# A change to a kernel

A Trainium2 kernel in Tile for eight cores. Each change is traced through the code before it is run; then its result is given, and at the end why.

## The inputs

From the reference program:

~~~python
D_MODEL = 1024
BATCH = 1
SEQ = 1024
DEPTH = 1
ATT_HEADS = 16
ATT_KV_HEADS = 4
ATT_GROUP = ATT_HEADS // ATT_KV_HEADS
ATT_HEAD_DIM = 64
WINDOW = 128
DN_HEADS = 8
DN_HEAD_DIM = 128
CONV_K = 4
CHUNK = 64
D_FF = 4 * D_MODEL
ATT_Q_W = ATT_HEADS * ATT_HEAD_DIM
ATT_KV_W = ATT_KV_HEADS * ATT_HEAD_DIM
DN_W = DN_HEADS * DN_HEAD_DIM
IN_SPLITS = (ATT_Q_W, ATT_KV_W, ATT_KV_W, DN_W, DN_W, DN_W, DN_W, DN_HEADS, DN_HEADS, D_MODEL, D_MODEL)
D_IN = ATT_Q_W + 2 * ATT_KV_W + 4 * DN_W + 2 * DN_HEADS + 2 * D_MODEL
ALPHA = (2 * DEPTH) ** 0.25
BETA_INIT = (8 * DEPTH) ** -0.25
LN_EPS = 1e-5
RMS_EPS = 1e-6
ADA_SCALE = 0.2
kernel_name = "hybrid_swa_sink_gdn_parallel_deepnorm_adaln"
_drawn_inputs = setup_float32
def setup_float32(seed: int = 0) -> dict:
    key = jax.random.key(0)
    ks = jax.random.split(key, 24)
    nrm = jax.random.normal
    L, D = DEPTH, D_MODEL
    dt = jnp.exp(jax.random.uniform(ks[8], (L, DN_HEADS), minval=np.log(1e-3), maxval=np.log(1e-1)))
    return {
        "x": nrm(ks[0], (BATCH, SEQ, D), jnp.float32),
        "c": nrm(ks[1], (BATCH, D), jnp.float32),
        "w_ada": nrm(ks[2], (L, D, 6 * D), jnp.float32) * (ADA_SCALE * D ** -0.5),
        "b_ada": nrm(ks[3], (L, 6 * D), jnp.float32) * 0.01,
        "w_in": nrm(ks[4], (L, D, D_IN), jnp.float32) * D ** -0.5,
        "conv_w": nrm(ks[5], (L, CONV_K, 3 * DN_W), jnp.float32) * CONV_K ** -0.5,
        "a_log": jnp.log(jax.random.uniform(ks[6], (L, DN_HEADS), minval=1.0, maxval=16.0)),
        "dt_bias": dt + jnp.log(-jnp.expm1(-dt)),
        "sinks": nrm(ks[7], (L, ATT_HEADS), jnp.float32),
        "dn_norm_w": 1.0 + 0.02 * nrm(ks[9], (L, DN_HEAD_DIM), jnp.float32),
        "w_oa": nrm(ks[10], (L, ATT_Q_W, D), jnp.float32) * ATT_Q_W ** -0.5,
        "w_ob": nrm(ks[11], (L, DN_W, D), jnp.float32) * DN_W ** -0.5,
        "w_out": nrm(ks[12], (L, D, D), jnp.float32) * (BETA_INIT * D ** -0.5),
        "ln1_g": 1.0 + 0.02 * nrm(ks[13], (L, D), jnp.float32),
        "ln1_b": 0.02 * nrm(ks[14], (L, D), jnp.float32),
        "w_ff1": nrm(ks[15], (L, D, D_FF), jnp.float32) * D ** -0.5,
        "b_ff1": 0.02 * nrm(ks[16], (L, D_FF), jnp.float32),
        "w_ff2": nrm(ks[17], (L, D_FF, D), jnp.float32) * (BETA_INIT * D_FF ** -0.5),
        "b_ff2": 0.02 * nrm(ks[18], (L, D), jnp.float32),
        "ln2_g": 1.0 + 0.02 * nrm(ks[19], (L, D), jnp.float32),
        "ln2_b": 0.02 * nrm(ks[20], (L, D), jnp.float32),
    }
def setup_float32(seed=0):
    import zlib
    import numpy as np
    out = dict(_drawn_inputs(seed))
    spreads = {}
    factors = {'b_ada': 4.918,
     'sinks': 200.0,
     'dn_norm_w': 24.949,
     'ln1_b': 2.77,
     'b_ff1': 4.669,
     'b_ff2': 4.067,
     'ln2_g': 22.849,
     'ln2_b': 23.695,
     'w_oa': 4.531,
     'ln1_g': 2.677}
    for name, (base, spread) in spreads.items():
        noise = np.random.default_rng([zlib.crc32(name.encode()), seed]).standard_normal(out[name].shape)
        drawn = base * np.exp(spread * noise) if base else spread * noise
        out[name] = __import__('jax').numpy.asarray(drawn.astype(out[name].dtype))
    for name, factor in factors.items():
        out[name] = (out[name] * factor).astype(out[name].dtype)
    return out
def setup_inputs():
    return {k: jnp.asarray(v).astype(jnp.bfloat16) for k, v in setup_float32(0).items()}
~~~

## The kernel

This version passes the check below. Parts that the changes do not touch are left out, as marked.

~~~python
import numpy as np
import ml_dtypes
from concourse import mybir
from concourse.replica_groups import get_cc_xor_peer_info
import concourse.bass as bass
import concourse.tile as tile
BF = mybir.dt.bfloat16
F32 = mybir.dt.float32
AF = mybir.ActivationFunctionType
ALU = mybir.AluOpType
AX = mybir.AxisListType
G = [list(range(8))]
ALPHA = 2.0 ** 0.25
P = 128
def input_shard_spec():
    a = ("core_a", "core_b", "hbm")
    return {
        "w_ada": (None, a, None),
        "c": (None, a),
        "sinks": (None, a),
        "a_log": (None, a),
        "dt_bias": (None, a),
    }
def _constants():
    i = np.arange(P)[:, None]
    j = np.arange(P)[None, :]
# ... lines 27 to 42 left out
def kernel(tc, ins, outs):
    nc = tc.nc
    pid = nc.partition_id()
    kv = pid // 2
    x, w_in, w_ada = ins["x"][0], ins["w_in"][0], ins["w_ada"][0]
    cst_dram = nc.inline_tensor(_constants(), name="cmats")
    def bc(ap, n):
        return ap.unsqueeze(2).to_broadcast([ap.shape[0], ap.shape[1], n])
    def bcm(ap, n):
        return ap.unsqueeze(1).to_broadcast([ap.shape[0], n, ap.shape[1]])
    def after(a, b, sync=True):
        cls = mybir.DependencyClass.Sync if sync else mybir.DependencyClass.NoSync
        tc.add_manual_dep(a.ins, b.ins.name, mybir.DependencyInfo(cls, mybir.DependencyReason.DATA), reason="order")
    cpool = tc.tile_pool(name="const", bufs=1)
    bpool = tc.tile_pool(name="big", bufs=1)
    ppool = tc.tile_pool(name="psum", bufs=1, space=bass.MemoryType.PSUM)
    with cpool as cp, bpool as bp, ppool as ps:
        def mm():
            return dict(tag="mm", bufs=2)
        def tr():
            return dict(tag="tr", bufs=2)
        def at():
            return dict(tag="at", bufs=2)
        K = 1024
        def big(shape, name, off, dt=BF):
            return bp.tile(list(shape), dt, name=name, offset=int(off * K))
        uT = big([P, 8, 1024], "uT", 0)
        wT = big([P, 8, 512], "wT", 16)
        wA = big([P, 8, P], "wA", 24)
        wB = big([P, 8, 144], "wB", 30)
        xr = [big([P, 2, 1024], f"xr{b}", 33 + 4 * b) for b in range(4)]
        wada = big([P, 6144], "wada", 49)
        dgw = big([P, 12, P], "dgw", 61)
        wg = [big([P, 8, 512], f"wg{i}", off) for i, off in enumerate((80, 88, 49, 112))]
        woa = big([P, 8, 1024], "woa", 64)
        wob = big([P, 8, 1024], "wob", 80)
        cb = cp.tile([P, 1], BF, name="cb")
        pack = cp.tile([P, P], BF, name="pack")
        pack2 = cp.tile([P, P], BF, name="pack2")
        nc.vector.memset(pack[:], 0.0)
        nc.vector.memset(pack2[:], 0.0)
        with tc.manual_schedule(engines={mybir.EngineType.SP}):
# ... lines 85 to 88 left out
            nc.scalar.dma_start(out=pack[0:12, :], in_=cwv[:, bass.ds(pid * P, P)])
            def load_x(j):
                return nc.sync.dma_start(out=xr[j][:], in_=x[j * 256:(j + 1) * 256, :].rearrange("(b p) d -> p b d", p=P))
            load_x(0)
            load_x(1)
            winv = w_in.rearrange("(k p) c -> p k c", p=P)
            T_OFF = {"k": 2560, "q": 1536, "v": 3584, "a": 0}
            T_IDX = {"k": 0, "q": 1, "v": 2, "a": 3}
            def load_T(t):
                i = T_IDX[t]
                return nc.sync.dma_start(out=wT[:, :, i * P:(i + 1) * P], in_=winv[:, :, bass.ds(pid * P + T_OFF[t], P)])
            ident = cp.tile([P, P], BF, name="ident")
            ones = cp.tile([P, P], BF, name="ones")
# ... lines 102 to 105 left out
            mhalf = cp.tile([P, 16], F32, name="mhalf")
            nc.gpsimd.memset(mhalf[:], -0.5)
            cm = cp.tile([P, 1280], BF, name="cm")
            MASK = {l: cm[:, (l - 1) * 64:l * 64] for l in range(2, 6)}
# ... lines 110 to 112 left out
            cth = cp.tile([P, 1], F32, name="cth")
            cact = cp.tile([P, 1], BF, name="cact")
# ... lines 115 to 117 left out
            mod = cp.tile([P, 48], F32, name="mod")
            def mod_partial(t0, t1, nm):
                n = t1 - t0
                pm = ps.tile([P, n], F32, name="pm" + nm, **tr())
                for t in range(t0, t1):
                    nc.tensor.matmul(pm[:, t - t0:t - t0 + 1], lhsT=wada[:, t * P:(t + 1) * P], rhs=cact[:], start=True, stop=True)
                part = cp.tile([P, n], F32, name="modp" + nm)
                return part, nc.vector.tensor_copy(part[:], pm[:])
            def mod_reduce(t0, t1, nm, part):
                gat = cp.tile([P, 8, t1 - t0], F32, name="modg" + nm)
                with tc.collective(replica_groups=G, shared_outs=[gat[:]], sems=1) as cc:
                    inc = cc.remote_dma_broadcast_einops(gat[:], part[:], remote_sem=cc.sems[0], repeat="R p f -> S p R f")
                    cc.wait_inc(cc.sems[0], inc, acquire=[gat[:]])
                return nc.vector.tensor_reduce(mod[:, t0:t1], gat[:].rearrange("p r f -> p f r"), axis=AX.X, op=ALU.add)
            part, part_done = mod_partial(0, 16, "a")
# ... lines 133 to 140 left out
            sml = cp.tile([P, 4], BF, name="sml")
# ... lines 142 to 149 left out
            nc.sync.dma_start(out=pack2[8:16, :], in_=ins["ln1_b"][0].rearrange("(a b) -> a b", b=P))
            nc.sync.dma_start(out=pack2[16:48, :], in_=ins["b_ff1"][0].rearrange("(a b) -> a b", b=P))
            nc.sync.dma_start(out=pack2[48:49, :], in_=ins["dn_norm_w"][:, :])
            nc.sync.dma_start(out=wada[:, 2048:6144], in_=w_ada[:, 2048:6144])
            for i in (0, 1, 3):
                last_load = nc.sync.dma_start(out=wg[i][:], in_=winv[:, :, 5648 + 512 * i:6160 + 512 * i])
        XT = (dict(tag="c0"), dict(tag="c1"), at(), at())
        def x_transposes(hf):
            tiles = []
            for kp in range(4):
                xt = ps.tile([P, 2, 512], BF, name=f"xt{hf}{kp}", **(XT[kp] if hf == 0 or kp > 1 else tr()))
                for b in range(4):
                    for kk in range(2):
                        k = 2 * kp + kk
                        nc.tensor.transpose(xt[:, kk, b * P:(b + 1) * P], xr[2 * hf + b // 2][:, b % 2, k * P:(k + 1) * P], ident[:])
                tiles.append(xt)
            return tiles
        packT = cp.tile([P, 60], F32, name="packT")
        pk = ps.tile([P, P], BF, name="pk", **tr())
# ... lines 169 to 171 left out
        mod1 = cp.tile([P, 8], F32, name="mod1")
        nc.vector.tensor_scalar(mod1[:], in0=packT[:, 20:28], scalar1=1.0, scalar2=None, op0=ALU.add)
        nc.vector.tensor_tensor(mod[:, 0:8], in0=mod[:, 0:8], in1=packT[:, 12:20], op=ALU.add)
        mod_done = nc.vector.tensor_tensor(mod[:, 8:16], in0=mod[:, 8:16], in1=mod1[:], op=ALU.add)
        def u_evac(hf, tiles):
            for k in range(8):
                src = tiles[k // 2][:, k % 2, :]
                dst = uT[:, k, hf * 512:(hf + 1) * 512]
                if k not in (1, 4, 6):
                    last = nc.vector.tensor_scalar(dst, in0=src, scalar1=mod[:, 8 + k:9 + k], scalar2=mod[:, k:k + 1], op0=ALU.mult, op1=ALU.add)
                else:
                    nc.scalar.activation(dst, src, AF.Identity, bias=mod[:, k:k + 1], scale=mod[:, 8 + k:9 + k])
            return last
        u_evac(0, xts)
        u_done = u_evac(1, x_transposes(1))
        def CW(t, j):
            return dgw[:, j * 3 + {"q": 0, "k": 1, "v": 2}[t], :]
        nc.gpsimd.tensor_tensor(out=dgw[:], in0=bcm(ident[:], 12), in1=bc(packT[:, 0:12], P), op=ALU.mult)
        gG = cp.tile([P, 2048], BF, name="gG")
        uTo = cp.tile([P, 8, P], BF, name="uTo")
        gt = {"g1": big([P, 1024], "gtg1", 26), "g2": cp.tile([P, 1024], BF, name="gtg2")}
        gt_rows = []
        obT = cp.tile([P, 8, P], BF, name="obT")
        oaT = cp.tile([P, 8, P], BF, name="oaT")
        with tc.tile_pool(name="ph1", bufs=1) as wp:
            EOFF = {"sqk": 45.5, "sqq": 45.5, "qz": 96, "kT2": 100}
            def w2(name, shape=(P, 8, P)):
                if name in EOFF:
                    return big(shape, name, EOFF[name])
                return wp.tile(list(shape), BF, name=name, tag={"glhs": "gl", "dge": "gl", "Kb": "kb", "vb": "kb", "KbT": "kbt", "ATm": "kbt"}.get(name, name))
            Mbd, Moff, Tf = w2("Mbd"), w2("Moff"), w2("Tf")
            TTb = [[w2(f"TTb{q}{i}", (P, 4, P)) for i in range(2)] for q in range(2)]
            qz = w2("qz", (P, 2, 1024))
            for t in (Mbd, Moff, Tf, qz):
                nc.vector.memset(t[:], 0.0)
            def proj_T(t, hf):
                i = T_IDX[t]
                p = ps.tile([P, 512], F32, name=f"pj{t}{hf}", **mm())
                for k in range(8):
                    nc.tensor.matmul(p[:], lhsT=wT[:, k, i * P:(i + 1) * P], rhs=uT[:, k, hf * 512:(hf + 1) * 512], start=(k == 0), stop=(k == 7))
                return p
            def conv_silu(t):
                slot = {"k": 0, "q": 1, "v": 0}[t]
                xc = big([P, 1027], "xc" + t, 41 + 2.03125 * slot)
                th = big([P, 1024], "th" + t, 33 + 4 * slot, F32)
                h = w2("h" + t, (P, 1024))
                nc.gpsimd.memset(xc[:, 0:3], 0.0)
                for hf in range(2):
                    p = proj_T(t, hf)
                    nc.scalar.activation(xc[:, 3 + hf * 512:3 + (hf + 1) * 512], p[:], AF.Copy)
                    y = ps.tile([P, 512], F32, name=f"y{t}{hf}", **(XT[hf] if t == "k" else mm()))
                    for j in range(4):
                        nc.tensor.matmul(y[:], lhsT=CW(t, j), rhs=xc[:, hf * 512 + j:hf * 512 + j + 512], start=(j == 0), stop=(j == 3))
                    s = slice(hf * 512, (hf + 1) * 512)
                    nc.scalar.activation(th[:, s], y[:], AF.Tanh, scale=0.5)
                    nc.vector.scalar_tensor_tensor(h[:, s], in0=th[:, s], scalar=1.0, in1=y[:], op0=ALU.add, op1=ALU.mult)
                return h
            def inv_norm(h, nm, mul):
                sq = w2("sq" + nm, (P, 1024))
                nc.vector.tensor_tensor(sq[:], in0=h[:], in1=h[:], op=ALU.mult)
                pss = ps.tile([P, 8], F32, name="ss" + nm, **tr())
                for n in range(8):
                    nc.tensor.matmul(pss[:, n:n + 1], lhsT=sq[:, n * P:(n + 1) * P], rhs=ones[:, 0:1], start=True, stop=True)
                r = wp.tile([P, 8], F32, name="r" + nm)
                nc.vector.tensor_scalar(r[:], in0=pss[:], scalar1=mul, scalar2=4e-6 * mul, op0=ALU.mult, op1=ALU.add)
                ri = wp.tile([P, 8], F32, name="ri" + nm)
                return ri, nc.gpsimd.tensor_tensor(out=ri[:], in0=r[:], in1=mhalf[:, 0:8], op=ALU.pow), r
# ... lines 239 to 242 left out
            kdI = wp.tile([P, 8, 256], BF, name="kdI")
            addT = wp.tile([P, 8, 256], BF, name="addT")
            H0, H1 = slice(0, 64), slice(64, 128)
            for q in range(2):
                Q = slice(4 * q, 4 * q + 4)
                pkr = ps.tile([P, 4, P], BF, name=f"pkr{q}", **tr())
# ... lines 249 to 252 left out
            for q in range(2):
                Q = slice(4 * q, 4 * q + 4)
                pt = ps.tile([P, 4, P], BF, name=f"pkTh{q}", **tr())
# ... lines 256 to 260 left out
            ba = wp.tile([P, 8, 16], F32, name="ba")
            for b0, nb in ((0, 3), (3, 3), (6, 2)):
                pb = ps.tile([P, 3, 144], F32, name=f"pb{b0}", **mm())
# ... lines 264 to 270 left out
            smf = wp.tile([P, 4], F32, name="smf")
            after(nc.vector.tensor_copy(smf[:], sml[:]), u_done, sync=False)
            nsink = wp.tile([P, 2], F32, name="nsink")
            nc.vector.tensor_scalar(nsink[:], in0=smf[:, 2:4], scalar1=-1.0, scalar2=None, op0=ALU.mult)
            bsel = wp.tile([P, 8, 2], F32, name="bsel")
            nc.vector.tensor_copy(bsel[:, :, 0:1], ba[:, :, bass.ds(pid, 1)])
            nc.vector.tensor_copy(bsel[:, :, 1:2], ba[:, :, bass.ds(pid + 8, 1)])
            beta = wp.tile([P, 8], F32, name="beta")
            nc.scalar.activation(beta[:], bsel[:, :, 0], AF.Tanh, scale=0.5)
            nc.vector.tensor_scalar(beta[:], in0=beta[:], scalar1=1.0, scalar2=0.5, op0=ALU.add, op1=ALU.mult)
            ea = wp.tile([P, 1], F32, name="ea")
            nc.scalar.activation(ea[:], smf[:, 0:1], AF.Exp)
            sz = wp.tile([P, 8], F32, name="sz")
            az = wp.tile([P, 8], F32, name="az")
# ... lines 285 to 289 left out
            gb = wp.tile([P, 8], BF, name="gb")
            nc.vector.tensor_scalar(gb[:], in0=sz[:], scalar1=ea[:, 0:1], scalar2=-1.0, op0=ALU.mult, op1=ALU.mult)
            nb_ = wp.tile([P, 24], F32, name="nb_")
            nc.vector.tensor_scalar(nb_[:, 0:8], in0=beta[:], scalar1=-1.0, scalar2=None, op0=ALU.mult)
            nc.vector.tensor_scalar(nb_[:, 16:24], in0=beta[:], scalar1=0.5, scalar2=None, op0=ALU.mult)
            for q in range(2):
                Q = slice(4 * q, 4 * q + 4)
                nc.vector.tensor_tensor(Kb[:, Q, :], in0=Kh[:, Q, :], in1=bc(nb_[:, 4 * q:4 * q + 4], P), op=ALU.mult)
                pt = ps.tile([P, 4, P], BF, name=f"pkTb{q}", **tr())
# ... lines 299 to 301 left out
            pg = ps.tile([P, 16], F32, name="pg", **tr())
            after(nc.tensor.matmul(pg[:, 0:8], lhsT=triU, rhs=gb[:], start=True, stop=True), kb_last, sync=False)
            nc.tensor.matmul(pg[:, 8:16], lhsT=ones[:], rhs=gb[:], start=True, stop=True)
            gc = wp.tile([P, 24], F32, name="gc")
            nc.vector.tensor_copy(gc[:, 0:16], pg[:])
            nc.vector.tensor_tensor(gc[:, 16:24], in0=gc[:, 8:16], in1=gc[:, 0:8], op=ALU.subtract)
            eg = wp.tile([P, 24], F32, name="eg")
            nc.scalar.activation(eg[:], gc[:], AF.Exp)
            egb = wp.tile([P, 16], BF, name="egb")
# ... lines 311 to 313 left out
            DT = w2("DT")
            for q in range(2):
                pd = ps.tile([P, 4, P], F32, name=f"pd{q}", **tr())
# ... lines 317 to 321 left out
            for q in range(2):
                Q = slice(4 * q, 4 * q + 4)
                pM = ps.tile([P, 4, P], F32, name=f"pM{q}", **tr())
# ... lines 325 to 330 left out
            packT2 = cp.tile([P, 49], F32, name="packT2")
            pk2 = ps.tile([P, P], BF, name="pk2", **tr())
# ... lines 333 to 336 left out
            for nm, t0 in (("g1", 16), ("g2", 40)):
                gtb = wp.tile([P, 8], BF, name="gtb" + nm)
# ... lines 339 to 341 left out
                for q in range(2):
                    def emit(nm=nm, q=q, dg=dg):
                        pgt = ps.tile([P, 512], F32, name=f"pgt{nm}{q}", **tr())
                        nc.tensor.matmul(pgt[:], lhsT=ones[:], rhs=dg[:, 4 * q:4 * q + 4, :].rearrange("p a b -> p (a b)"), start=True, stop=True)
                        nc.scalar.activation(gt[nm][:, q * 512:(q + 1) * 512], pgt[:], AF.Identity, bias=1.0)
                    gt_rows.append(emit)
            ATm = w2("ATm")
            lt, AT, A = [], [], []
            for q in range(2):
                Q = slice(4 * q, 4 * q + 4)
# ... lines 352 to 354 left out
                lp = ps.tile([P, 4, 64], F32, name=f"lp{q}", **tr())
                for i in range(4):
                    nc.tensor.matmul(lp[:, i, :], lhsT=Mbd[:, 4 * q + i, :], rhs=identc, start=True, stop=True)
                t = wp.tile([P, 4, 64], BF, name=f"A{q}", tag=f"Pe{q}", bufs=2)
                nc.vector.tensor_tensor(t[:], in0=lp[:], in1=bcm(mask4, 4), op=ALU.mult)
                A.append(t)
            for q in range(2):
                xp = ps.tile([P, 4, 64], F32, name=f"xp{q}", **tr())
# ... lines 363 to 366 left out
                X1 = wp.tile([P, 4, 64], BF, name=f"X1{q}", tag=f"Pe{q}", bufs=2)
                nc.scalar.activation(X1[:], xp[:], AF.Copy)
                a = ps.tile([P, 4, 64], F32, name=f"lt{q}", tag=f"c{q}")
# ... lines 370 to 373 left out
            for l in range(1, 6):
                for q in range(2):
                    Te = wp.tile([P, 4, 2, 64], BF, name=f"Te{l}{q}", tag=f"Te{q}", bufs=2)
                    nc.scalar.activation(Te[:], lt[q][:].unsqueeze(2).to_broadcast([P, 4, 2, 64]), AF.Copy)
                    W = ps.tile([P, 512], F32, name=f"W{l}{q}", **tr())
# ... lines 379 to 384 left out
                    Pe = wp.tile([P, 4, 64], BF, name=f"Pe{l}{q}", tag=f"Pe{q}", bufs=2)
# ... lines 386 to 394 left out
                    else:
                        Q = slice(4 * q, 4 * q + 4)
                        nc.gpsimd.tensor_copy(Tf[H0, Q, H0], Te[H0, :, 0, :])
                        nc.gpsimd.tensor_copy(Tf[H1, Q, H1], Te[H1, :, 0, :])
                        t6 = ps.tile([P, 4, 64], F32, name=f"t6{q}", **tr())
                        for i in range(4):
                            nc.tensor.matmul(t6[:, i, :], lhsT=TTe[:, i, :], rhs=Pe[:, i, :], start=True, stop=True)
                        nc.scalar.activation(Tf[H1, Q, H0], t6[H1, :, :], AF.Copy)
            for hf in range(2):
                p = proj_T("a", hf)
                for h in range(2):
                    nc.scalar.activation(qz[64 * h:64 * h + 64, h, hf * 512:(hf + 1) * 512], p[64 * h:64 * h + 64, :], AF.Copy, scale=-0.125)
            kT2 = w2("kT2", (P, 1024))
            pkt = ps.tile([P, 8, P], BF, name="pkt", **at())
# ... lines 409 to 412 left out
            mx = wp.tile([P, 16], F32, name="mx")
            den = wp.tile([P, 16], F32, name="den")
            es = wp.tile([P, 16], F32, name="es")
            for n in range(8):
# ... lines 417 to 419 left out
                sc = ps.tile([P, 2, 256], F32, name=f"sc{n}", **at())
# ... lines 421 to 436 left out
                pT = wp.tile([P, 4, P], BF, name="pT", tag="pT", bufs=2)
# ... lines 438 to 444 left out
            poa = ps.tile([P, 8, P], BF, name="poa", **at())
# ... lines 446 to 450 left out
            hq = conv_silu("q")
            _, _, rq2 = inv_norm(hq, "q", 128.0)
            eq = wp.tile([P, 8], F32, name="eq")
            nc.vector.tensor_scalar(eq[:], in0=rq2[:], scalar1=128e-6, scalar2=None, op0=ALU.mult)
            hv = conv_silu("v")
            zs = wp.tile([P, 8, P], BF, name="zs")
            for q in range(2):
                pA = ps.tile([P, 4, P], F32, name=f"pA{q}", **mm())
# ... lines 459 to 462 left out
                thz = big([P, 4, P], f"thz{q}", 57 + 2 * q, F32)
                nc.scalar.activation(thz[:], pA[:], AF.Tanh, scale=0.5)
                nc.vector.scalar_tensor_tensor(zs[:, 4 * q:4 * q + 4, :], in0=thz[:], scalar=1.0, in1=pA[:], op0=ALU.add, op1=ALU.mult)
            nc.gpsimd.tensor_copy(uTo[:], uT[:, :, bass.ds(pid * P, P)])
            def gate(c, tag):
                pgg = ps.tile([P, 512], F32, name=f"pgg{c}", **tag)
                for k in range(8):
                    nc.tensor.matmul(pgg[:], lhsT=uTo[:, k, :], rhs=wg[c][:, k, :], start=(k == 0), stop=(k == 7))
                nc.scalar.activation(gG[:, c * 512:(c + 1) * 512], pgg[:], AF.Tanh, scale=0.5)
            gate(0, dict(tag="c0"))
            gate(1, dict(tag="c1"))
            nc.gpsimd.tensor_tensor(out=kdI[:, :, 0:P], in0=Kh[:], in1=bc(eg[:, 16:24], P), op=ALU.mult)
            nc.gpsimd.tensor_tensor(out=nkbg[:], in0=Kh[:], in1=bc(nb_[:, 8:16], P), op=ALU.mult)
            for q in range(2):
                pI = ps.tile([P, 4, P], F32, name=f"pI{q}", **mm())
                for i in range(4):
                    n = 4 * q + i
                    nc.tensor.matmul(pI[:, i, :], lhsT=KhT[:, n, :], rhs=hq[:, n * P:(n + 1) * P], start=True, stop=True)
                nc.vector.tensor_tensor(kdI[:, 4 * q:4 * q + 4, P:256], in0=pI[:], in1=DT[:, 4 * q:4 * q + 4, :], op=ALU.mult)
            dge = w2("dge")
            for out_, col in ((dge[:], 0), (addT[:, :, 0:P], 8)):
                after(nc.gpsimd.tensor_tensor(out=out_, in0=bcm(ident[:], 8), in1=bc(egb[:, col:col + 8], P), op=ALU.mult), rk_done, sync=False)
            for q in range(2):
                pe = ps.tile([P, 4, P], F32, name=f"pe{q}", **mm())
                nc.tensor.matmul(pe[:], lhsT=ones[:], rhs=dge[:, 4 * q:4 * q + 4, :], start=True, stop=True)
                nc.vector.tensor_tensor(addT[:, 4 * q:4 * q + 4, P:256], in0=pe[:], in1=hq[:, q * 512:(q + 1) * 512].rearrange("p (n c) -> p n c", c=P), op=ALU.mult)
            pvr = ps.tile([P, 8, P], BF, name="pvr", **mm())
            for n in range(8):
                nc.tensor.transpose(pvr[:, n, :], hv[:, n * P:(n + 1) * P], ident[:])
            vb = w2("vb")
            nc.vector.tensor_tensor(vb[:], in0=pvr[:], in1=bc(nb_[:, 16:24], P), op=ALU.mult)
            XY = wp.tile([P, 8, 256], BF, name="XY")
            AQ = wp.tile([P, 8, 256], BF, name="AQ")
            for j in range(4):
                px = ps.tile([P, 2, 256], F32, name=f"px{j}", **tr())
                for i in range(2):
                    n = 2 * j + i
                    nc.tensor.matmul(px[:, i, :], lhsT=Tf[:, n, :], rhs=kdI[:, n, :], start=True, stop=True)
                nc.scalar.activation(XY[:, 2 * j:2 * j + 2, :], px[:], AF.Copy)
                pa = ps.tile([P, 2, 256], F32, name=f"pa{j}", **at())
                for i in range(2):
                    n = 2 * j + i
                    nc.tensor.matmul(pa[:, i, :], lhsT=nkbg[:, n, :], rhs=XY[:, n, :], start=True, stop=True)
                nc.vector.tensor_tensor(AQ[:, 2 * j:2 * j + 2, :], in0=pa[:], in1=addT[:, 2 * j:2 * j + 2, :], op=ALU.add)
            obr = wp.tile([P, 8, P], BF, name="obr")
            po = []
            for q in range(2):
                t = ps.tile([P, 4, P], F32, name=f"po{q}", tag=f"c{q}")
# ... lines 511 to 514 left out
            S = None
            for n in range(8):
                if n > 0:
                    nc.tensor.matmul(po[n // 4][:, n % 4, :], lhsT=AQ[:, n, P:256], rhs=S[:], start=False, stop=True, skip_group_check=True)
                if n < 7:
                    pS = ps.tile([P, P], F32, name=f"pS{n}", **tr())
# ... lines 521 to 523 left out
                    S = wp.tile([P, P], BF, name=f"S{n}", tag="S", bufs=2)
                    nc.scalar.activation(S[:], pS[:], AF.Copy)
            ms = wp.tile([P, 8], F32, name="ms")
            fo = wp.tile([P, 8], F32, name="fo")
            nwh = wp.tile([P, 1], F32, name="nwh")
            nc.vector.tensor_scalar(nwh[:], in0=packT2[:, 48:49], scalar1=0.5 * 128.0 ** 0.5, scalar2=None, op0=ALU.mult)
            junk = wp.tile([P, P], F32, name="junk")
            for n0, n1 in ((0, 4), (4, 6), (6, 8)):
# ... lines 532 to 536 left out
                pob = ps.tile([P, n1 - n0, P], BF, name=f"pob{n0}", **tr())
                for n in range(n0, n1):
                    nc.vector.scalar_tensor_tensor(obr[:, n, :], in0=po[n // 4][:, n % 4, :], scalar=fo[:, n:n + 1], in1=zs[:, n, :], op0=ALU.mult, op1=ALU.mult)
                for n in range(n0, n1):
                    nc.tensor.transpose(pob[:, n - n0, :], obr[:, n, :], ident[:])
                nc.scalar.activation(obT[:, sl, :], pob[:], AF.Copy, scale=nwh[:, 0:1])
        oaG = cp.tile([P, 8, P], BF, name="oaG")
        obG = cp.tile([P, 8, P], BF, name="obG")
        pairs = ((oaT, oaG), (obT, obG))
        with tc.collective(replica_groups=G, shared_outs=[dst[:] for _, dst in pairs], sems=2) as cc:
            for i, (src, dst) in enumerate(pairs):
                inc = cc.remote_dma_broadcast_einops(dst[:], src[:], remote_sem=cc.sems[i], rearrange="R p S f -> S p R f")
                trig = cc.last_trigger
                cc.wait_inc(cc.sems[i], inc, acquire=[dst[:]])
        chain = [last_load]
        def ld(out, in_, hold=True):
            d = nc.sync.dma_start(out=out, in_=in_)
            after(d, chain[0], sync=False)
            chain[0] = d
            if hold:
                tc.add_manual_dep(d.ins, getattr(trig, "ins", trig).name, mybir.DependencyInfo(mybir.DependencyClass.Sync, mybir.DependencyReason.DATA), reason="order")
        def load_w(w, nm, hold):
            v = ins[nm][0].rearrange("(k p) d -> p k d", p=P)
            for i in range(2):
                ld(w[:, 4 * i:4 * i + 4, :], v[:, 4 * i:4 * i + 4, :], hold)
        wout = big([P, 8, 1024], "wout", 96)
        with tc.tile_pool(name="ph2", bufs=1, reuse_waits="tile") as wp:
            wff1, wff2 = [None] * 8, [None] * 8
            w1v = ins["w_ff1"][0].rearrange("(k p) f -> p k f", p=P)
            w2v = ins["w_ff2"][0].rearrange("(k p) d -> p k d", p=P)
            def load_ff(kind, i, off, hold=True):
                nm = f"wff{kind}{i}"
                shape = [P, 8, 512] if kind == 1 else [P, 4, 1024]
                t = wp.tile(shape, BF, name=nm) if off is None else big(shape, nm, off)
                (wff1 if kind == 1 else wff2)[i] = t
                for h in range(2):
                    if kind == 1:
                        ld(t[:, 4 * h:4 * h + 4, :], w1v[:, 4 * h:4 * h + 4, i * 512:(i + 1) * 512], hold)
                    else:
                        ld(t[:, 2 * h:2 * h + 2, :], w2v[:, 4 * i + 2 * h:4 * i + 2 * h + 2, :], hold)
            load_w(woa, "w_oa", False)
            ld(wg[2][:], winv[:, :, 6672:7184], False)
            load_ff(2, 1, 16, False)
            load_ff(1, 1, 41, False)
            load_ff(2, 0, 33, False)
            load_w(wob, "w_ob", False)
            load_w(wout, "w_out", True)
            xo = big([P, 1024], "xo", 59)
            ld(xo[:], x[bass.ds(pid * P, P), :])
            load_ff(1, 0, 112)
            for kind, i, off in ((1, 2, None), (2, 2, None)):
                load_ff(kind, i, off)
            for kind, i, off in ((1, 3, 0), (2, 3, None), (1, 4, 8), (2, 4, 24),
                                 (1, 5, 64), (2, 5, 72), (1, 6, 80), (2, 6, 88), (1, 7, 96), (2, 7, 104)):
                load_ff(kind, i, off)
            rows = {}
            for i, nm in enumerate(("ln1_g", "ln1_b", "b_ff2", "ln2_g", "ln2_b")):
                rows[nm] = big([P, 1024], "row_" + nm, 49 + 2 * i)
                ld(rows[nm][:], ins[nm][:, :].to_broadcast([P, 1024]))
            for k in range(8):
                eng = nc.gpsimd if k in (3, 7) else nc.vector
                eng.tensor_tensor(out=wout[:, k, :], in0=wout[:, k, :], in1=gt["g1"][:], op=ALU.mult)
            A2 = wp.tile([P, 8], F32, name="A2")
            B2 = wp.tile([P, 8], F32, name="B2")
            s2p = wp.tile([P, 8], F32, name="s2p")
# ... lines 602 to 605 left out
            ta = wp.tile([P, 1024], BF, name="ta", tag="t0")
            tb = wp.tile([P, 1024], BF, name="tb", tag="t1")
            for yi, (og, w, dst, go, tg) in enumerate(((oaG, woa, ta, 0, at), (obG, wob, tb, 1024, mm))):
                if yi:
                    gate(2, mm())
                    gate(3, mm())
                for q in range(2):
                    py = ps.tile([P, 512], F32, name=f"py{go}{q}", **tg())
# ... lines 614 to 616 left out
            bg = wp.tile([P, 1024], F32, name="bg")
            nc.gpsimd.tensor_tensor(out=bg[:], in0=gt["g2"][:], in1=rows["b_ff2"][:], op=ALU.mult)
            mT = wp.tile([P, 8, P], BF, name="mT", tag="t2")
            for q in range(2):
                s = slice(q * 512, (q + 1) * 512)
                pmt = ps.tile([P, 4, P], BF, name=f"pmt{q}", **tr())
# ... lines 623 to 627 left out
            r1 = wp.tile([P, 1024], F32, name="r1", tag="rr")
            BS = nc.vector.BN_STATS_DIM
            st = wp.tile([P, 2, BS], F32, name="st")
            def layer_norm_stats(mv, st):
                nc.vector.bn_aggr(mv[:, 0:2], st[:])
                nc.vector.tensor_scalar(mv[:, 2:3], in0=mv[:, 1:2], scalar1=1e-5, scalar2=None, op0=ALU.add)
                nc.gpsimd.tensor_tensor(out=mv[:, 2:3], in0=mv[:, 2:3], in1=mhalf[:, 0:1], op=ALU.pow)
            pw = [ps.tile([P, 512], F32, name=f"pw{q}", tag=f"c{q}") for q in range(2)]
# ... lines 636 to 639 left out
            warm = ps.tile([P, 512], F32, name="warm", **mm())
# ... lines 641 to 646 left out
            mv = wp.tile([P, 4], F32, name="mv")
            layer_norm_stats(mv, st)
            nrm = wp.tile([P, 1024], BF, name="nrm")
            u2T = wp.tile([P, 8, P], BF, name="u2T")
            for q in range(2):
                s = slice(q * 512, (q + 1) * 512)
                nc.vector.tensor_scalar(nrm[:, s], in0=r1[:, s], scalar1=mv[:, 0:1], scalar2=mv[:, 2:3], op0=ALU.subtract, op1=ALU.mult)
                pn = ps.tile([P, 4, P], BF, name=f"pn{q}", **tr())
# ... lines 655 to 663 left out
            pf = [ps.tile([P, 512], F32, name="pf0", tag="c0"), ps.tile([P, 256], F32, name="pf1", tag="c1"), ps.tile([P, 256], F32, name="pf2", **at())]
            hT = []
            for f4 in range(8):
                ph = ps.tile([P, 4, P], F32, name=f"ph{f4}", **(tr() if f4 % 2 else mm()))
# ... lines 668 to 670 left out
                if f4 % 2 == 0:
                    hT.append(wp.tile([P, 8, P], BF, name=f"hT{f4}", tag=f"t{f4 // 2}"))
                rl = wp.tile([P, 4, P], F32, name="rl", tag="rl", bufs=2)
# ... lines 674 to 687 left out
            r2 = wp.tile([P, 1024], F32, name="r2", tag="rr")
            st2 = wp.tile([P, 4, BS], F32, name="st2")
# ... lines 690 to 695 left out
            mv2 = wp.tile([P, 4], F32, name="mv2")
            layer_norm_stats(mv2, st2)
            yo = cp.tile([P, 1024], BF, name="yo")
# ... lines 699 to 701 left out
            yt = wp.tile([P, 512], BF, name="yt")
# ... lines 703 to 711 left out
            with tc.collective(replica_groups=G, shared_outs=[yG[:]], sems=4) as cc:
                for arm in tc.SwitchCoreId([mybir.EngineType.Pool]):
# ... lines 714 to 718 left out
                    else:
                        cc.wait_entry_barrier(synchronizes=[yG[:]])
                        n = [bin(get_cc_xor_peer_info(arm.logical + d, d, node_id_4=arm.node_id_4).peer_dma_mask).count("1") for d in range(8)]
                        for h, s in enumerate(yh):
                            cc.wait_inc(cc.sems[2 * h], sum(n[1:4]), acquire=[yG[:, 1:4, s]])
                            cc.wait_inc(cc.sems[2 * h + 1], sum(n[4:8]), acquire=[yG[:, 4:8, s]])
            for s in yh:
                nc.sync.dma_start(out=ov[:, 1:4, s], in_=yG[:, 1:4, s])
                nc.scalar.dma_start(out=ov[:, 4:8, s], in_=yG[:, 4:8, s])
~~~

## The check

Each version is built for the chip and then run in the instruction-level simulator with its race detector on. The run must end, and the outputs must be finite and agree with the reference within bounds. A version can fail by a data race, a semaphore race, a deadlock, NaN or inf, wrong values, a read of memory that it has not written, or a refusal by the build. The simulator fills memory that was never written with NaN and refuses most reads of bytes that still belong to an earlier tile. Tile gives a tile its slot at its first write; tiles of one tag take their slots in the order in which the code first writes them, while other ready work may be reordered; a deadlock over slots is found when the kernel is built.

## Change 1, to the kernel above

~~~diff
--- before.py
+++ after.py
@@ -73,7 +73,7 @@
         xr = [big([P, 2, 1024], f"xr{b}", 33 + 4 * b) for b in range(4)]
         wada = big([P, 6144], "wada", 49)
         dgw = big([P, 12, P], "dgw", 61)
-        wg = [big([P, 8, 512], f"wg{i}", off) for i, off in enumerate((80, 88, 49, 112))]
+        wg = [big([P, 8, 512], f"wg{i}", off) for i, off in enumerate((49, 112, 16, 33))]
         woa = big([P, 8, 1024], "woa", 64)
         wob = big([P, 8, 1024], "wob", 80)
         cb = cp.tile([P, 1], BF, name="cb")
@@ -151,7 +151,7 @@
             nc.sync.dma_start(out=pack2[16:48, :], in_=ins["b_ff1"][0].rearrange("(a b) -> a b", b=P))
             nc.sync.dma_start(out=pack2[48:49, :], in_=ins["dn_norm_w"][:, :])
             nc.sync.dma_start(out=wada[:, 2048:6144], in_=w_ada[:, 2048:6144])
-            for i in (0, 1, 3):
+            for i in (1,):
                 last_load = nc.sync.dma_start(out=wg[i][:], in_=winv[:, :, 5648 + 512 * i:6160 + 512 * i])
         XT = (dict(tag="c0"), dict(tag="c1"), at(), at())
         def x_transposes(hf):
@@ -194,11 +194,11 @@
         obT = cp.tile([P, 8, P], BF, name="obT")
         oaT = cp.tile([P, 8, P], BF, name="oaT")
         with tc.tile_pool(name="ph1", bufs=1) as wp:
-            EOFF = {"sqk": 45.5, "sqq": 45.5, "qz": 96, "kT2": 100}
+            EOFF = {"qz": 96, "kT2": 100, "hk": 120, "Kb": 122, "KbT": 124, "ATm": 124, "Kh": 126, "Moff": 128, "TTb00": 130, "TTb01": 131, "TTb10": 132, "TTb11": 133, "Mbd": 134, "vb": 61}
             def w2(name, shape=(P, 8, P)):
                 if name in EOFF:
                     return big(shape, name, EOFF[name])
-                return wp.tile(list(shape), BF, name=name, tag={"glhs": "gl", "dge": "gl", "Kb": "kb", "vb": "kb", "KbT": "kbt", "ATm": "kbt"}.get(name, name))
+                return wp.tile(list(shape), BF, name=name, tag={"glhs": "gl", "dge": "gl", "sqk": "obr", "sqq": "obr"}.get(name, name))
             Mbd, Moff, Tf = w2("Mbd"), w2("Moff"), w2("Tf")
             TTb = [[w2(f"TTb{q}{i}", (P, 4, P)) for i in range(2)] for q in range(2)]
             qz = w2("qz", (P, 2, 1024))
@@ -212,8 +212,10 @@
                 return p
             def conv_silu(t):
                 slot = {"k": 0, "q": 1, "v": 0}[t]
-                xc = big([P, 1027], "xc" + t, 41 + 2.03125 * slot)
-                th = big([P, 1024], "th" + t, 33 + 4 * slot, F32)
+                if t == "k":
+                    xc = big([P, 1027], "xc" + t, 106)
+                else:
+                    xc = wp.tile([P, 2048], BF, name="xc" + t, tag={"q": "AQ", "v": "XY"}[t])
                 h = w2("h" + t, (P, 1024))
                 nc.gpsimd.memset(xc[:, 0:3], 0.0)
                 for hf in range(2):
@@ -223,8 +225,9 @@
                     for j in range(4):
                         nc.tensor.matmul(y[:], lhsT=CW(t, j), rhs=xc[:, hf * 512 + j:hf * 512 + j + 512], start=(j == 0), stop=(j == 3))
                     s = slice(hf * 512, (hf + 1) * 512)
-                    nc.scalar.activation(th[:, s], y[:], AF.Tanh, scale=0.5)
-                    nc.vector.scalar_tensor_tensor(h[:, s], in0=th[:, s], scalar=1.0, in1=y[:], op0=ALU.add, op1=ALU.mult)
+                    th = big([P, 512], f"th{t}{hf}", 33 + 4 * slot + 2 * hf, F32)
+                    nc.scalar.activation(th[:], y[:], AF.Tanh, scale=0.5)
+                    nc.vector.scalar_tensor_tensor(h[:, s], in0=th[:], scalar=1.0, in1=y[:], op0=ALU.add, op1=ALU.mult)
                 return h
             def inv_norm(h, nm, mul):
                 sq = w2("sq" + nm, (P, 1024))
@@ -341,7 +344,7 @@
                 nc.gpsimd.tensor_tensor(out=dg[:], in0=bcm(ident[:], 8), in1=bc(gtb[:], P), op=ALU.mult)
                 for q in range(2):
                     def emit(nm=nm, q=q, dg=dg):
-                        pgt = ps.tile([P, 512], F32, name=f"pgt{nm}{q}", **tr())
+                        pgt = ps.tile([P, 512], F32, name=f"pgt{nm}{q}", **at())
                         nc.tensor.matmul(pgt[:], lhsT=ones[:], rhs=dg[:, 4 * q:4 * q + 4, :].rearrange("p a b -> p (a b)"), start=True, stop=True)
                         nc.scalar.activation(gt[nm][:, q * 512:(q + 1) * 512], pgt[:], AF.Identity, bias=1.0)
                     gt_rows.append(emit)
@@ -400,6 +403,44 @@
                         for i in range(4):
                             nc.tensor.matmul(t6[:, i, :], lhsT=TTe[:, i, :], rhs=Pe[:, i, :], start=True, stop=True)
                         nc.scalar.activation(Tf[H1, Q, H0], t6[H1, :, :], AF.Copy)
+            hq = conv_silu("q")
+            _, _, rq2 = inv_norm(hq, "q", 128.0)
+            eq = wp.tile([P, 8], F32, name="eq")
+            nc.vector.tensor_scalar(eq[:], in0=rq2[:], scalar1=128e-6, scalar2=None, op0=ALU.mult)
+            hv = conv_silu("v")
+            nc.gpsimd.tensor_tensor(out=kdI[:, :, 0:P], in0=Kh[:], in1=bc(eg[:, 16:24], P), op=ALU.mult)
+            nc.gpsimd.tensor_tensor(out=nkbg[:], in0=Kh[:], in1=bc(nb_[:, 8:16], P), op=ALU.mult)
+            for q in range(2):
+                pI = ps.tile([P, 4, P], F32, name=f"pI{q}", **mm())
+                for i in range(4):
+                    n = 4 * q + i
+                    nc.tensor.matmul(pI[:, i, :], lhsT=KhT[:, n, :], rhs=hq[:, n * P:(n + 1) * P], start=True, stop=True)
+                nc.vector.tensor_tensor(kdI[:, 4 * q:4 * q + 4, P:256], in0=pI[:], in1=DT[:, 4 * q:4 * q + 4, :], op=ALU.mult)
+            dge = w2("dge")
+            for out_, col in ((dge[:], 0), (addT[:, :, 0:P], 8)):
+                after(nc.gpsimd.tensor_tensor(out=out_, in0=bcm(ident[:], 8), in1=bc(egb[:, col:col + 8], P), op=ALU.mult), rk_done, sync=False)
+            for q in range(2):
+                pe = ps.tile([P, 4, P], F32, name=f"pe{q}", **mm())
+                nc.tensor.matmul(pe[:], lhsT=ones[:], rhs=dge[:, 4 * q:4 * q + 4, :], start=True, stop=True)
+                nc.vector.tensor_tensor(addT[:, 4 * q:4 * q + 4, P:256], in0=pe[:], in1=hq[:, q * 512:(q + 1) * 512].rearrange("p (n c) -> p n c", c=P), op=ALU.mult)
+            pvr = ps.tile([P, 8, P], BF, name="pvr", **mm())
+            for n in range(8):
+                nc.tensor.transpose(pvr[:, n, :], hv[:, n * P:(n + 1) * P], ident[:])
+            vb = w2("vb")
+            nc.vector.tensor_tensor(vb[:], in0=pvr[:], in1=bc(nb_[:, 16:24], P), op=ALU.mult)
+            XY = wp.tile([P, 8, 256], BF, name="XY")
+            AQ = wp.tile([P, 8, 256], BF, name="AQ")
+            for j in range(4):
+                px = ps.tile([P, 2, 256], F32, name=f"px{j}", **tr())
+                for i in range(2):
+                    n = 2 * j + i
+                    nc.tensor.matmul(px[:, i, :], lhsT=Tf[:, n, :], rhs=kdI[:, n, :], start=True, stop=True)
+                nc.scalar.activation(XY[:, 2 * j:2 * j + 2, :], px[:], AF.Copy)
+                pa = ps.tile([P, 2, 256], F32, name=f"pa{j}", **mm())
+                for i in range(2):
+                    n = 2 * j + i
+                    nc.tensor.matmul(pa[:, i, :], lhsT=nkbg[:, n, :], rhs=XY[:, n, :], start=True, stop=True)
+                nc.vector.tensor_tensor(AQ[:, 2 * j:2 * j + 2, :], in0=pa[:], in1=addT[:, 2 * j:2 * j + 2, :], op=ALU.add)
             for hf in range(2):
                 p = proj_T("a", hf)
                 for h in range(2):
@@ -448,11 +489,6 @@
             nc.scalar.activation(oaT[:], poa[:], AF.Copy)
             for emit in gt_rows:
                 emit()
-            hq = conv_silu("q")
-            _, _, rq2 = inv_norm(hq, "q", 128.0)
-            eq = wp.tile([P, 8], F32, name="eq")
-            nc.vector.tensor_scalar(eq[:], in0=rq2[:], scalar1=128e-6, scalar2=None, op0=ALU.mult)
-            hv = conv_silu("v")
             zs = wp.tile([P, 8, P], BF, name="zs")
             for q in range(2):
                 pA = ps.tile([P, 4, P], F32, name=f"pA{q}", **mm())
@@ -463,47 +499,6 @@
                 thz = big([P, 4, P], f"thz{q}", 57 + 2 * q, F32)
                 nc.scalar.activation(thz[:], pA[:], AF.Tanh, scale=0.5)
                 nc.vector.scalar_tensor_tensor(zs[:, 4 * q:4 * q + 4, :], in0=thz[:], scalar=1.0, in1=pA[:], op0=ALU.add, op1=ALU.mult)
-            nc.gpsimd.tensor_copy(uTo[:], uT[:, :, bass.ds(pid * P, P)])
-            def gate(c, tag):
-                pgg = ps.tile([P, 512], F32, name=f"pgg{c}", **tag)
-                for k in range(8):
-                    nc.tensor.matmul(pgg[:], lhsT=uTo[:, k, :], rhs=wg[c][:, k, :], start=(k == 0), stop=(k == 7))
-                nc.scalar.activation(gG[:, c * 512:(c + 1) * 512], pgg[:], AF.Tanh, scale=0.5)
-            gate(0, dict(tag="c0"))
-            gate(1, dict(tag="c1"))
-            nc.gpsimd.tensor_tensor(out=kdI[:, :, 0:P], in0=Kh[:], in1=bc(eg[:, 16:24], P), op=ALU.mult)
-            nc.gpsimd.tensor_tensor(out=nkbg[:], in0=Kh[:], in1=bc(nb_[:, 8:16], P), op=ALU.mult)
-            for q in range(2):
-                pI = ps.tile([P, 4, P], F32, name=f"pI{q}", **mm())
-                for i in range(4):
-                    n = 4 * q + i
-                    nc.tensor.matmul(pI[:, i, :], lhsT=KhT[:, n, :], rhs=hq[:, n * P:(n + 1) * P], start=True, stop=True)
-                nc.vector.tensor_tensor(kdI[:, 4 * q:4 * q + 4, P:256], in0=pI[:], in1=DT[:, 4 * q:4 * q + 4, :], op=ALU.mult)
-            dge = w2("dge")
-            for out_, col in ((dge[:], 0), (addT[:, :, 0:P], 8)):
-                after(nc.gpsimd.tensor_tensor(out=out_, in0=bcm(ident[:], 8), in1=bc(egb[:, col:col + 8], P), op=ALU.mult), rk_done, sync=False)
-            for q in range(2):
-                pe = ps.tile([P, 4, P], F32, name=f"pe{q}", **mm())
-                nc.tensor.matmul(pe[:], lhsT=ones[:], rhs=dge[:, 4 * q:4 * q + 4, :], start=True, stop=True)
-                nc.vector.tensor_tensor(addT[:, 4 * q:4 * q + 4, P:256], in0=pe[:], in1=hq[:, q * 512:(q + 1) * 512].rearrange("p (n c) -> p n c", c=P), op=ALU.mult)
-            pvr = ps.tile([P, 8, P], BF, name="pvr", **mm())
-            for n in range(8):
-                nc.tensor.transpose(pvr[:, n, :], hv[:, n * P:(n + 1) * P], ident[:])
-            vb = w2("vb")
-            nc.vector.tensor_tensor(vb[:], in0=pvr[:], in1=bc(nb_[:, 16:24], P), op=ALU.mult)
-            XY = wp.tile([P, 8, 256], BF, name="XY")
-            AQ = wp.tile([P, 8, 256], BF, name="AQ")
-            for j in range(4):
-                px = ps.tile([P, 2, 256], F32, name=f"px{j}", **tr())
-                for i in range(2):
-                    n = 2 * j + i
-                    nc.tensor.matmul(px[:, i, :], lhsT=Tf[:, n, :], rhs=kdI[:, n, :], start=True, stop=True)
-                nc.scalar.activation(XY[:, 2 * j:2 * j + 2, :], px[:], AF.Copy)
-                pa = ps.tile([P, 2, 256], F32, name=f"pa{j}", **at())
-                for i in range(2):
-                    n = 2 * j + i
-                    nc.tensor.matmul(pa[:, i, :], lhsT=nkbg[:, n, :], rhs=XY[:, n, :], start=True, stop=True)
-                nc.vector.tensor_tensor(AQ[:, 2 * j:2 * j + 2, :], in0=pa[:], in1=addT[:, 2 * j:2 * j + 2, :], op=ALU.add)
             obr = wp.tile([P, 8, P], BF, name="obr")
             po = []
             for q in range(2):
@@ -540,6 +535,14 @@
                 for n in range(n0, n1):
                     nc.tensor.transpose(pob[:, n - n0, :], obr[:, n, :], ident[:])
                 nc.scalar.activation(obT[:, sl, :], pob[:], AF.Copy, scale=nwh[:, 0:1])
+            nc.gpsimd.tensor_copy(uTo[:], uT[:, :, bass.ds(pid * P, P)])
+            def gate(c, tag):
+                pgg = ps.tile([P, 512], F32, name=f"pgg{c}", **tag)
+                for k in range(8):
+                    nc.tensor.matmul(pgg[:], lhsT=uTo[:, k, :], rhs=wg[c][:, k, :], start=(k == 0), stop=(k == 7))
+                nc.scalar.activation(gG[:, c * 512:(c + 1) * 512], pgg[:], AF.Tanh, scale=0.5)
+            gate(0, at())
+            gate(1, at())
         oaG = cp.tile([P, 8, P], BF, name="oaG")
         obG = cp.tile([P, 8, P], BF, name="obG")
         pairs = ((oaT, oaG), (obT, obG))
@@ -575,23 +578,22 @@
                     else:
                         ld(t[:, 2 * h:2 * h + 2, :], w2v[:, 4 * i + 2 * h:4 * i + 2 * h + 2, :], hold)
             load_w(woa, "w_oa", False)
+            load_w(wob, "w_ob", False)
+            ld(wg[0][:], winv[:, :, 5648:6160], False)
+            load_ff(1, 0, 41, False)
+            load_ff(2, 0, 120, False)
             ld(wg[2][:], winv[:, :, 6672:7184], False)
-            load_ff(2, 1, 16, False)
-            load_ff(1, 1, 41, False)
-            load_ff(2, 0, 33, False)
-            load_w(wob, "w_ob", False)
+            load_ff(1, 1, 128, False)
+            ld(wg[3][:], winv[:, :, 7184:7696], False)
             load_w(wout, "w_out", True)
             xo = big([P, 1024], "xo", 59)
             ld(xo[:], x[bass.ds(pid * P, P), :])
-            load_ff(1, 0, 112)
-            for kind, i, off in ((1, 2, None), (2, 2, None)):
-                load_ff(kind, i, off)
-            for kind, i, off in ((1, 3, 0), (2, 3, None), (1, 4, 8), (2, 4, 24),
-                                 (1, 5, 64), (2, 5, 72), (1, 6, 80), (2, 6, 88), (1, 7, 96), (2, 7, 104)):
+            for kind, i, off in ((2, 1, 0), (1, 2, 8), (2, 2, None), (1, 3, None), (2, 3, 16), (1, 4, 33), (2, 4, 49), (1, 5, 112),
+                                 (2, 5, 64), (1, 6, 72), (2, 6, 24), (1, 7, 80), (2, 7, 88)):
                 load_ff(kind, i, off)
             rows = {}
             for i, nm in enumerate(("ln1_g", "ln1_b", "b_ff2", "ln2_g", "ln2_b")):
-                rows[nm] = big([P, 1024], "row_" + nm, 49 + 2 * i)
+                rows[nm] = big([P, 1024], "row_" + nm, 96 + 2 * i)
                 ld(rows[nm][:], ins[nm][:, :].to_broadcast([P, 1024]))
             for k in range(8):
                 eng = nc.gpsimd if k in (3, 7) else nc.vector
@@ -605,10 +607,10 @@
             nc.vector.tensor_tensor(B2[:], in0=B2[:], in1=mod[:, 24:32], op=ALU.add)
             ta = wp.tile([P, 1024], BF, name="ta", tag="t0")
             tb = wp.tile([P, 1024], BF, name="tb", tag="t1")
-            for yi, (og, w, dst, go, tg) in enumerate(((oaG, woa, ta, 0, at), (obG, wob, tb, 1024, mm))):
+            for yi, (og, w, dst, go, tg) in enumerate(((oaG, woa, ta, 0, mm), (obG, wob, tb, 1024, mm))):
                 if yi:
-                    gate(2, mm())
-                    gate(3, mm())
+                    gate(2, at())
+                    gate(3, at())
                 for q in range(2):
                     py = ps.tile([P, 512], F32, name=f"py{go}{q}", **tg())
                     for r in range(8):
~~~

### Trace

1. The hunks, in order.
 - `wg` offsets become (49, 112, 16, 33) KiB.
 - The early load loop shrinks from `(0, 1, 3)` to `(1,)`.
 - `EOFF` sends hk, Kb, KbT, ATm, Kh, Moff, TTb*, Mbd to 120-136 KiB and vb to 61; `sqk`/`sqq` take tag "obr".
 - `xc`: k at 106, q under tag "AQ", v under tag "XY"; `th` becomes one 2 KiB tile per half.
 - `pgt` moves from tr to at.
 - conv q/v, kdI, nkbg, dge, addT, vb, XY and AQ move ahead of attention; `pa` moves from at to mm.
 - `uTo`, `gate`, `gate(0, at())` and `gate(1, at())` move to the end of the ph1 block.
 - The ph2 loads are reordered and re-placed, and gain `ld(wg[0]...)` and `ld(wg[3]...)`; rows move from 49 to 96.
 - First `py` goes to mm, gates 2 and 3 to at.

2. Space. The ph1 pool loses Mbd 2, Moff 2, four TTb at 1, hk 2, tag kb 2, tag kbt 2 and Kh 2, which is 16 KiB. The printed end of the fixed area goes from 120 KiB (`wg[3]` at 112 plus 8) to 136 KiB (Mbd at 134 plus 2), also 16 KiB. ph2 keeps two 8 KiB weight tiles under None where three stood. `xc` of 2048 bf16 is 4096 bytes, equal to `[P, 8, 256]` bf16 of AQ and XY; `sq` is 2048 bytes, equal to obr. The printed changes cancel; left-out tiles prevent a complete total.

3. Does conv read beyond what `xc` holds? The `memset` writes columns 0:3, half 0 writes 3:515 and half 1 writes 515:1027. For hf=0, j=0 the read is 0:512; hf=0, j=3 reads 3:515; hf=1, j=3 reads 515:1027. The unused columns 1027:2048 are never read. Each `th` half is written in full by Tanh before `scalar_tensor_tensor` reads it.

4. Do the new tags cross? AQ holds xcq and then AQ; XY holds xcv and then XY; "obr" holds sqk, sqq and then obr. The earlier holder's readers in each (conv matmuls, or the `ss` matmuls) need nothing from the later holder. The moved block finds its inputs already made: `Tf` ends with `nc.scalar.activation(Tf[H1, Q, H0], t6[H1, :, :], AF.Copy)` just above it, and `eg`, `nb_`, `DT` are traced earlier. Some writes of `nb_` and of the level loop are left out and are not judged.

5. vb at 61-63 lies over dgw at 61-64. The last use of dgw is `lhsT=CW(t, j)` in `conv_silu("v")`; `vb` is written from `pvr`, which transposes `hv`, the product of that conv. The order follows from data, so this overlap closes.

6. PSUM tags. mm serves pI, pe, pvr, pa and then `proj_T("a")`; each is evacuated before the one two places later needs its slot. c0/c1 go from lt to po, with the gates no longer between. The at tag carries poa, four pgt, then the gates. The footprint stays 2+2+2+1+1 banks, and the Trainium skill's page "PSUM — Partial Sum Buffer" gives 8 banks of 2 KiB per partition; a gate output of 512 fp32 fills one bank exactly.

7. Who writes each `wg` tile before its first read? After the change the printed early loop is `for i in (1,):` with `last_load = nc.sync.dma_start(out=wg[i][:], ...)`. Its only trip, i=1, fills `wg[1]` with columns 6160:6672. `last_load` stays defined, so `chain = [last_load]` is sound.

8. `gate(c, tag)` reads `rhs=wg[c][:, k, :]` for k=0 to 7. The inserted `gate(0, at())` stands inside `with tc.tile_pool(name="ph1", bufs=1)`, before the `oaG`/`obG` collective. For c=0, k=0 the matmul reads `wg[0][:, 0, :]`; k=4 and k=7 read likewise. The printed write of that tile is `ld(wg[0][:], winv[:, :, 5648:6160], False)` in the ph2 block, after `load_w(wob, "w_ob", False)`. In code order that is after the gate.

9. Could dependency tracking turn this around? Dependencies come from the access history as instructions are traced. When gate 0 is traced, `wg[0]` has no printed writer, so the matmul gets no read-after-write edge. The later DMA is recorded against an earlier reader, so its edge runs from the matmul to the DMA, the wrong direction. `after(d, chain[0], sync=False)` orders the DMA only behind other loads. No semaphore tells TensorE that columns 5648:6160 have landed.

10. Could the bytes at 49-57 hold something usable? They were filled as part of `wada` (49-61), columns of `w_ada`, under another tile's name. A read through `wg[0]` therefore meets a tile without a write: bytes that still belong to the earlier tile, or no slot at all. It does not meet the gate weights. Left-out lines 133-140 and 142-149 sit near the load block, but the original loop was itself the load of tile 0, and the new ph2 load shows that it moved there.

11. The other gates. Gate 1 reads `wg[1]`, loaded early at 112-120. Gates 2 and 3 are traced in the `yi` loop, after `ld(wg[2][:], ...6672:7184)` and `ld(wg[3][:], ...7184:7696)`; both ranges continue 5648 + 512·i, and 7696 equals D_IN. Only gate 0 is ahead of its load.

12. Does the load chain close on itself? wff2_3 at 16 waits for `wg[2]`, thus gate 2, which needs uTo and an earlier load. wff1_4 at 33 waits for gate 3 likewise. wff2_5 and wff1_6 wait for woa's readers, wff1_7 and wff2_7 for wob's. The rows at 96-106 wait for wout, whose output matmuls need mT. `bg` needs row b_ff2 but is not an operand of any printed step towards `pw`; the rows are last in the chain. No cycle appears in the printed lines.

13. Weighing. Steps 7 to 10 give a fault on every schedule: `gate(0, at())` consumes `wg[0]` before the code that fills it. It could surface as a slot deadlock, since a tile gets its slot at its first write, or as a build refusal, but the plain description is a read of memory not written for that tile. Values would be wrong too, though the read is met first. The forecast is a failure by an unwritten or foreign read.

Verdict before the run: it reads memory that it has not written, or goes out of bounds (chance of passing: 4 in 100).

### Result

The version read memory that it had not written, or went out of bounds.

~~~text
concourse.bass_interp.WorkerFailure: Worker process crashed during simulation: 1 (exit code 1), 2 (exit code 1), 3 (exit code 1), 4 (exit code 1), 5 (exit code 1), 6 (exit code 1), 7 (exit code 1), 8 (exit code 1)
Worker 1 raised RuntimeError: Attempt to read data for sbuf tensor wg0_120 (id: 16) accessed memory that's potentially conflicting with
- wada_118 (line 68, id: 14)
(The other workers' errors are in this exception's `raised`, and on stderr.)
~~~

## Trying a fix

Step 8 found this fault, and step 10 its bytes: `wg0` and `wada` both start at 49 KiB. A repair must put gate 0 behind `ld(wg[0][:], ...)`. Moving gate 0 keeps the new load order; before the `yi` loop, `gG[:, 0:512]` is still ready for `ta`, its likely reader.

~~~diff
--- before.py
+++ after.py
@@ -542,5 +542,4 @@
                     nc.tensor.matmul(pgg[:], lhsT=uTo[:, k, :], rhs=wg[c][:, k, :], start=(k == 0), stop=(k == 7))
                 nc.scalar.activation(gG[:, c * 512:(c + 1) * 512], pgg[:], AF.Tanh, scale=0.5)
-            gate(0, at())
             gate(1, at())
         oaG = cp.tile([P, 8, P], BF, name="oaG")
@@ -606,4 +605,5 @@
             nc.vector.tensor_tensor(B2[:], in0=s2p[:], in1=packT2[:, 8:16], op=ALU.mult)
             nc.vector.tensor_tensor(B2[:], in0=B2[:], in1=mod[:, 24:32], op=ALU.add)
+            gate(0, at())
             ta = wp.tile([P, 1024], BF, name="ta", tag="t0")
             tb = wp.tile([P, 1024], BF, name="tb", tag="t1")
~~~

Gate 0 now depends on the DMA of columns 5648:6160. That load waits for the last use of `wada` and follows only woa and wob in the chain; wff2_4, which takes 49 KiB later, waits for gate 0, so no cycle appears. The at tag keeps two banks and merely takes pgg1 before pgg0. No SBUF is added. A second placement or slot fault in left-out lines remains possible, but success is more likely. Chance of passing: 77 in 100.

The patched version passed the check.

The run confirms the cause and the move of gate 0 behind its load; the patched version was not run on a chip. It cures the fault and gives up only gate 0's place at the end of ph1. The forecast's "follows only woa and wob in the chain" is false: `chain = [last_load]` puts the `wg[1]` load ahead of them too. `ta` as reader of `gG[:, 0:512]` was a guess at left-out lines.

## Why change 1 failed

The deciding rules are Tile's tracking of accesses in code order and the checker's refusal to read an earlier tile's bytes. In the passing original, the loop `(0, 1, 3)` loaded tile 0 before any gate.

By the code a chip would be harmed too: the eight matmuls would multiply by leftover `w_ada` data, and the tanh of that goes into the first 512 columns of `gG`. Not run on a chip.

The trace in hindsight. Steps 7 to 10 hold and decided the case.

Step 2 is false where it says "The printed changes cancel": that holds for ph1 (16 KiB out, 16 in). For ph2 its own figures give 16 KiB of fixed growth against one 8 KiB tile fewer, a net 8 KiB more. It admitted that no total could be formed.

Steps 2, 4 and 10 met left-out lines; step 13's deadlock or refusal was a hedge, and the message removes it. The patched version keeps these offsets, tags and the load order, and it passed, which settles the doubt on space and bears out `vb` over `dgw` (step 5) and the load chain of step 12. No second fault showed.

To carry over. When a change moves a tile's load or a consumer of that tile, check that the load is written before the first read, and which older tile shares that fixed offset.
